# A change to a kernel

A Trainium2 kernel in raw Bass. Each change is traced through the code before it is run; then its result is given, and at the end why.

## The inputs

From the reference program:

~~~python
D_MODEL = 1024
BATCH = 1
SEQ = 1024
DEPTH = 1
DEC_BATCH = 1
DEC_SEQ = 32
PAST_LEN = 128
CHUNK = 64
HEAD_DIM = 64
CONV_DIM = 256
CONV_K = 3
FOX_HEADS = 8
FOX_DIM = FOX_HEADS * HEAD_DIM
MEM_HEADS = 4
MEM_DIM = MEM_HEADS * HEAD_DIM
N_MEM = 256
MIX_DIM = CONV_DIM + FOX_DIM + MEM_DIM
IN_COLS = 3 * CONV_DIM + 3 * FOX_DIM + FOX_HEADS + MEM_DIM
D_FF = 2816
Q_BLOCK = 128
EPS = 1e-6
F32 = jnp.float32
kernel_name = 'hybrid_streaming_conv_fox_memory_step'
_drawn_inputs = setup_inputs
def setup_inputs(seed: int = 0) -> dict:
    key = jax.random.key(seed)
    ks = jax.random.split(key, 32)
    def nrm(k, shape, scale=1.0):
        return jax.random.normal(k, shape, F32) * scale
    def gain(k, n):
        return 1.0 + 0.02 * jax.random.normal(k, (DEPTH, n), F32)
    return {
        'x_prompt': nrm(ks[0], (BATCH, SEQ, D_MODEL)),
        'x_sample': nrm(ks[1], (DEC_BATCH, DEC_SEQ, D_MODEL)),
        'cache_fox_k': nrm(ks[2], (DEPTH, DEC_BATCH, PAST_LEN, FOX_HEADS, HEAD_DIM)),
        'cache_fox_v': nrm(ks[3], (DEPTH, DEC_BATCH, PAST_LEN, FOX_HEADS, HEAD_DIM)),
        'cache_fox_logf': jax.nn.log_sigmoid(2.0 + nrm(ks[4], (DEPTH, DEC_BATCH, PAST_LEN, FOX_HEADS), 0.5)),
        'state_conv': nrm(ks[5], (DEPTH, DEC_BATCH, CONV_K - 1, CONV_DIM)),
        'cache_mem_k': nrm(ks[6], (DEPTH, DEC_BATCH, N_MEM, MEM_HEADS, HEAD_DIM)),
        'cache_mem_v': nrm(ks[7], (DEPTH, DEC_BATCH, N_MEM, MEM_HEADS, HEAD_DIM)),
        'mem_prompt': nrm(ks[8], (BATCH, N_MEM, D_MODEL)),
        'norm_ffn1': gain(ks[9], D_MODEL),
        'w_ffn1_gate': nrm(ks[10], (DEPTH, D_MODEL, D_FF), D_MODEL ** -0.5),
        'w_ffn1_up': nrm(ks[11], (DEPTH, D_MODEL, D_FF), D_MODEL ** -0.5),
        'w_ffn1_down': nrm(ks[12], (DEPTH, D_FF, D_MODEL), D_FF ** -0.5),
        'norm_mix': gain(ks[13], D_MODEL),
        'w_in': nrm(ks[14], (DEPTH, D_MODEL, IN_COLS), D_MODEL ** -0.5),
        'b_forget': 2.0 + nrm(ks[15], (DEPTH, FOX_HEADS), 0.5),
        'conv_w': nrm(ks[16], (DEPTH, CONV_K, CONV_DIM), CONV_K ** -0.5),
        'conv_b': nrm(ks[17], (DEPTH, CONV_DIM), 0.02),
        'q_norm_fox': gain(ks[18], HEAD_DIM),
        'k_norm_fox': gain(ks[19], HEAD_DIM),
        'q_norm_mem': gain(ks[20], HEAD_DIM),
        'k_norm_mem': gain(ks[21], HEAD_DIM),
        'norm_mem': gain(ks[22], D_MODEL),
        'w_mem_kv': nrm(ks[23], (DEPTH, D_MODEL, 2 * MEM_DIM), D_MODEL ** -0.5),
        'w_out': nrm(ks[24], (DEPTH, MIX_DIM, D_MODEL), MIX_DIM ** -0.5),
        'norm_ffn2': gain(ks[25], D_MODEL),
        'w_ffn2_gate': nrm(ks[26], (DEPTH, D_MODEL, D_FF), D_MODEL ** -0.5),
        'w_ffn2_up': nrm(ks[27], (DEPTH, D_MODEL, D_FF), D_MODEL ** -0.5),
        'w_ffn2_down': nrm(ks[28], (DEPTH, D_FF, D_MODEL), D_FF ** -0.5),
        'norm_final': gain(ks[29], D_MODEL),
    }
def setup_inputs(seed=0):
    import zlib
    import numpy as np
    out = dict(_drawn_inputs(seed))
    spreads = {}
    factors = {'cache_fox_logf': 33.176,
     'norm_ffn1': 4.687,
     'conv_b': 34.477,
     'q_norm_fox': 48.733,
     'k_norm_fox': 7.917,
     'q_norm_mem': 8.0,
     'k_norm_mem': 11.071,
     'norm_mem': 2.786,
     'norm_ffn2': 7.963,
     'norm_final': 8.569,
     'state_conv': 3.53}
    for name, (base, spread) in spreads.items():
        noise = np.random.default_rng([zlib.crc32(name.encode()), seed]).standard_normal(out[name].shape)
        drawn = base * np.exp(spread * noise) if base else spread * noise
        out[name] = __import__('jax').numpy.asarray(drawn.astype(out[name].dtype))
    for name, factor in factors.items():
        out[name] = (out[name] * factor).astype(out[name].dtype)
    return out
~~~

## The kernel

This version passes the check below. Parts that the changes do not touch are left out, as marked.

~~~python
import concourse.bass as bass
import concourse.mybir as mybir
from concourse.alu_op_type import AluOpType as ALU
from contextlib import ExitStack, nullcontext
F32 = mybir.dt.float32
F32R = mybir.dt.float32r
BF16 = mybir.dt.bfloat16
ACT = mybir.ActivationFunctionType
AX = mybir.AxisListType
P = 128
EPS = 1e-6
MASKED = -1e30
EXP_LN_SET = "natural_log_exp_and_others"
SILU_SET = "silu_and_others"
def hybrid_step(nc, i, o):
    D = i["x_prompt"].shape[2]
    SEQ = i["x_prompt"].shape[1]
    DEC = i["x_sample"].shape[1]
    PAST = i["cache_fox_k"].shape[2]
# ... lines 20 to 22 left out
    CONV = i["state_conv"].shape[3]
    FH = i["b_forget"].shape[1]
    FOX = FH * HD
    MEM = i["w_mem_kv"].shape[2] // 2
    T = SEQ + DEC
    KT = D // P
# ... lines 29 to 31 left out
    TILES = [(t * P, min(P, T - t * P)) for t in range((T + P - 1) // P)]
    NT = len(TILES)
    PT = SEQ // P
    NF = DFF // (2 * P)
    HALF, QC = T // 2, T // 4
    NI = 2 * NF
    KEYS = SEQ + PAST + DEC
# ... lines 39 to 44 left out
    with ctx:
        def sb(name, shape, dt=F32, scope=ctx):
            return scope.enter_context(nc.sbuf_tensor(name, shape, dt))
        def sem(name):
            return ctx.enter_context(nc.semaphore(name))
        PS = ctx.enter_context(nc.psum_tensor("banks", [P, 8 * 512], F32))
        def bank(b, n, rows=P):
            return PS[0:rows, 512 * b:512 * b + n]
        raw = sb("w_raw", [P, 4, KT * P])
        ps = ExitStack()
        sb("beside_memory", [P, 3, KT * P], F32, ps)
        memtok1 = sb("mem_by_token", [P, D], F32, ps)
# ... lines 57 to 59 left out
        whi = sb("w_hi", [P, 4, KT * P], F32R)
        wlo = sb("w_lo", [P, 4, KT * P], F32R)
        ident = sb("ident", [P, P])
# ... lines 63 to 80 left out
        HH, HL = (HH0, HH1), (HL0, HL1)
# ... lines 82 to 84 left out
        SS = sb("w_sums", [P, 4, 4 * P], F32, g1)
# ... lines 86 to 96 left out
        VO = sb("v_and_ones", [P, NT + 1, PAIR, P], F32, ax)
# ... lines 98 to 114 left out
        hh = sb("h_hi", [P, KT, T], F32R, ms_)
        hl = sb("h_lo", [P, KT, T], F32R, ms_)
# ... lines 117 to 135 left out
        pastl = sb("past_logf", [P, FH], F32, cs)
# ... lines 137 to 149 left out
        FL = sb("logf_rows", [FH, KEYS], F32, fs)
        FC = sb("F_rows", [FH, KEYS], F32, fs)
        FN = sb("minusF_rows", [FH, KEYS], F32, fs)
# ... lines 153 to 168 left out
        memtok = [raw[:, 3, :], memtok1[:, :]]
# ... lines 170 to 188 left out
        fg = semaphores("forget", "wloaded wsplit proj dve act past turned copied stored")
        W = semaphores("w_mixer", "loaded hi lo")
        CONVS = semaphores("conv", "proj stored state_loaded act dve")
        A = semaphores("att", "ck_loaded cv_loaded minusF_loaded proj squares sums rough nrm vcopied cturned past khi kdve "
                       "qhi qlo tturned tcopied scores smax mturned mcopied keyed expd pv rough_sum mixed stored")
        s_init = sem("attention_constants")
# ... lines 195 to 197 left out
        mp = semaphores("memprep", "loaded scaled act dve turned hi lo")
        fin = semaphores("final", "turned dve act gain stored_a stored_b stored_c")
        row_stored = (fin["stored_a"], fin["stored_b"], fin["stored_c"])
        ITER = {"conv": CONV // P, "fox": FOX // P, "mem": MEM // P}
# ... lines 202 to 212 left out
        def split3(eng, out, w_hi, w_lo, x_hi, x_lo, first, last, added=False):
# ... lines 214 to 219 left out
        PBANK = {"fox": [0, 1, 2, 3, 4, 5, 0, 1, 2], "mem": [0, 1, 2, 3, 4]}
# ... lines 221 to 252 left out
        def key_blocks(kind):
# ... lines 254 to 260 left out
            if kind == "fox":
                ends = [(SEQ, PAST, PT + 1, False), (SEQ + PAST, DEC, PT, True)]
            else:
                ends = [(NMEM + P * e, P, 2 + e, False) for e in range(2)]
            for x, at in enumerate(SAMPLE_AT[kind]):
                j, e = x % 2, x // 2
                kc, kr, vo, diag = ends[e]
                r.insert(n + at, (j, kc, kr, vo, SEQ, DEC, (7, 0)[j], 0, e == 0, e == 1, diag))
            return r
        BLOCKS = {k: key_blocks(k) for k in ("fox", "mem")}
        PARTS = {k: [(n, u[0], u[6], DEC if u[4] == SEQ else 512, 512 * (u[4] // 512))
                     for n, u in enumerate(BLOCKS[k]) if u[9]] for k in BLOCKS}
        HOOK = {"fox": [[t] for t in range(PT)], "mem": [[0, 1], [2, 3], [4, 5], [6, 7]]}
        TURN2 = {"fox": (9, 10), "mem": (3, 3)}
        SBANK = [2, 3, 6]
# ... lines 276 to 281 left out
        NTT = {k: len(TT[k]) for k in TT}
        NB = {k: len(BLOCKS[k]) for k in BLOCKS}
        NSTORED = {"fox": 96, "mem": 48}
        def upto(counts, g):
# ... lines 286 to 291 stand in the diff
        MBANK = 0
        POOL_SUMS = [(0, 1), (0, 1), (1,)]
        def sums_before(n, c):
            return 3 * sum(x < c for x in POOL_SUMS[n])
        TOK_BANK = [3, 4, 5, 7]
        OBANK = [0, 1, 2, 3, 4, 5, 6, 7]
        GSLOT = [0, 1, 2, 3, 4, 5, 6]
        USLOT = [7, 8, 9, 3, 4, 5, 6]
        CHAIN = [0, 1, 2, 0, 1, 2, 1]
# ... lines 301 to 311 left out
        def products(n):
            r = []
            for u in range(NU * n, NU * n + NU):
                zs = RUNS[u][2]
                for which in ("gate", "up"):
                    for x, z in enumerate(zs):
# ... lines 318 to 335 left out
        DBANK = [6, 7, 0, 1, 2, 3, 4, 5]
# ... lines 337 to 341 left out
        def _(sp):
            def load_x(c):
                for t in XG[c]:
                    s, n = TILES[t]
                    src = xp[s:s + n, :] if t < PT else xsm[:, :]
# ... lines 347 to 457 left out
            def load_mixer(v):
                kind, it = MIXER[v]
                src = {"conv": [(w_in, U0), (w_in, C0), (w_in, B0)], "fox": [(w_in, Q0), (w_in, K0), (w_in, V0)],
# ... lines 461 to 511 left out
            def store_tokens(g):
                kind, it = ATTEND[g]
                nt = PT if kind == "fox" else 2
                c = it * P
                last = NTT["fox"] // 2 if kind == "fox" else 1
                sp.wait_ge(A["tcopied"], upto(NTT, g) + last)
                dst = o[f"{kind}_k_prompt"][0, 0].rearrange("(t p) h d -> p t (h d)", p=P)
                sp.dma_start(dst[:, :, c:c + P], ktok[:, 0:nt, :]).then_inc(A["stored"], 16)
                if kind == "fox":
                    dst = o["fox_k_sample"][0, 0].rearrange("p h d -> p (h d)")
                    sp.dma_start(dst[:, c:c + P], ktok[0:DEC, PT, :]).then_inc(A["stored"], 16)
                sp.wait_ge(A["tcopied"], upto(NTT, g + 1))
                dst = o[f"{kind}_v_prompt"][0, 0].rearrange("(t p) h d -> p t (h d)", p=P)
                for j in range(PAIR):
                    sp.dma_start(dst[:, :, c + HD * j:c + HD * j + HD], VO[:, 0:nt, j, half_rows(j)])\
                      .then_inc(A["stored"], 16)
                    if kind == "fox":
                        sample = o["fox_v_sample"][0, 0].rearrange("p h d -> p (h d)")
                        sp.dma_start(sample[:, c + HD * j:c + HD * j + HD], VO[0:DEC, PT, j, half_rows(j)])\
                          .then_inc(A["stored"], 16)
            def load_w_out(b):
                sp.dma_start(raw[:, b % 4, :], w_out[b * P:(b + 1) * P, :]).then_inc(OUT[f"loaded{b % 4}"], 16)
            mem_rows = i["mem_prompt"][0].rearrange("(t p) d -> p t d", p=P)
            sp.wait_ge(FFN["wd_lo"], 4 * NF)
            sp.wait_ge(FFN["down_done"], 4 * NF)
            for t in range(2):
                sp.dma_start(memtok[t], mem_rows[:, t, :]).then_inc(mp["loaded"], 16)
            sp.wait_ge(fg["proj"], 3)
            sp.wait_ge(s_xkeep, 16)
            load_cached(0)
            sp.wait_ge(fg["dve"], 10)
            sp.dma_start(negF_rows, FN[:, :]).then_inc(fg["stored"], 16)
            sp.wait_ge(fg["stored"], 16)
            sp.wait_ge(fg["turned"], 1)
            load_minusF(0)
            sp.wait_ge(fg["copied"], 5)
            with nc.allow_non_contiguous_dma(reason="8 columns"):
                sp.dma_start(o["fox_logf_prompt"][0, 0].rearrange("(t p) h -> p t h", p=P), ltok[:, 0:PT, :])\
                  .then_inc(fg["stored"], 16)
                sp.dma_start(o["fox_logf_sample"][0, 0], ltok[0:DEC, PT, :]).then_inc(fg["stored"], 16)
            for g, (kind, it) in enumerate(ATTEND):
                v = ITER["conv"] + g
                if g + 1 < NG:
                    load_mixer(v + 1)
                else:
                    sp.wait_ge(W["lo"], 3 * len(MIXER))
                    for b in range(4):
# ... lines 559 to 566 left out
            sp.wait_ge(A["proj"], upto(NPROJ, NG))
            sp.wait_ge(MIX["stored"], 16 * (KT - 1))
            for b in range(3):
                sp.dma_start(mst[:, b, :], mix_rows[b]).then_inc(MIX[f"loaded{b}"], 16)
# ... lines 571 to 573 left out
            for b in range(3, 7):
                sp.wait_ge(MIX["lo"], b - 2)
                sp.dma_start(mst[:, b % 3, :], mix_rows[b]).then_inc(MIX[f"loaded{b % 3}"], 16)
# ... lines 577 to 591 left out
            sp.dma_start(raw[:, 3, :], i["norm_final"].broadcast_to((P, D))).then_inc(fin["gain"], 16)
            for t in range(NT):
# ... lines 594 to 596 left out
                sp.dma_start(dst, raw[0:n, t % 3, :]).then_inc(row_stored[t % 3], 16)
            for n, done in enumerate(row_stored):
                sp.wait_ge(done, 16 * len(range(n, NT, 3)))
            sp.wait_ge(CONVS["stored"], 32 * ITER["conv"])
            sp.wait_ge(fg["stored"], 48)
        @block.gpsimd
        def _(pool):
            pool.memset(ident[:, :], 0.0).then_inc(s_const, 1)
# ... lines 605 to 614 left out
            for m in (ident, identb):
# ... lines 616 to 619 left out
            def norm_sums(n, c):
# ... lines 621 to 623 left out
                for st, half in enumerate((4, 2)):
# ... lines 625 to 632 left out
            def ffn(n):
                f = FFN
                for g, (z, dh) in enumerate(GROUPS):
                    for p in range(NF):
                        e = 4 * NF * n + NF * g + p
                        pool.wait_ge(f["wd_hi"], e + 1)
                        pool.tensor_tensor(wlo[:, e % 4, :], raw[:, e % 4, :], whi[:, e % 4, :].bitcast(F32), ALU.subtract)\
                            .then_inc(f["wd_lo"], 1)
# ... lines 641 to 647 stand in the diff
                    w_lo(it, b)
            def split_in(v):
                if MIXER[v - 1][0] == "conv":
                    pool.wait_ge(CONVS["proj"], 9 * v)
                else:
                    pool.wait_ge(A["proj"], upto(NPROJ, v - ITER["conv"]))
# ... lines 654 to 660 stand in the diff
                norm_sums(1, c)
            pool.wait_ge(NORM[1]["lo"], 3 * KT)
            pool.memset(wfh[:, :, :].bitcast(F32), 0.0).then_inc(fg["wsplit"], 1)
            pool.memset(wfl[:, :, :].bitcast(F32), 0.0).then_inc(fg["wsplit"], 1)
# ... lines 665 to 668 left out
            pool.tensor_copy(wfh[:, :, 0:FH], wfr[:, :, :]).then_inc(fg["wsplit"], 1)
            pool.wait_ge(fg["wsplit"], 5)
            pool.tensor_tensor(wfl[:, :, 0:FH], wfr[:, :, :], wfh[:, :, 0:FH].bitcast(F32), ALU.subtract)\
# ... lines 672 to 674 left out
            pool.memset(KS2[:, :, :].bitcast(F32), 0.0).then_inc(s_init, 1)
            pool.memset(Q2[:, :, :].bitcast(F32), 0.0).then_inc(s_init, 1)
            for j in range(PAIR):
                pool.memset(VO[:, :, j, half_rows(1 - j)], 1.0).then_inc(s_init, 1)
            pool.wait_ge(s_init, 4)
            for j in range(PAIR):
                pool.memset(KS2[HD * (1 - j):HD * (1 - j) + 1, j, :].bitcast(F32), 1.0).then_inc(s_init, 1)
            pool.wait_ge(s_init, 6)
            split_in(ITER["conv"])
            pool.wait_ge(CONVS["stored"], 32 * ITER["conv"])
            pool.memset(mcol[:, :], 0.0).then_inc(s_init, 1)
            for v in range(ITER["conv"] + 1, len(MIXER)):
                if v == len(MIXER) - ITER["mem"] + 1:
                    for h in range(2):
                        pool.wait_ge(mp["hi"], h + 1)
                        ks = slice(4 * h, 4 * h + 4)
                        pool.tensor_tensor(meml[:, ks, :], memf[h], memh[:, ks, :].bitcast(F32), ALU.subtract)\
                            .then_inc(mp["lo"], 1)
                split_in(v)
            for b in range(KT):
                pool.wait_ge(OUT["hi"], b + 1)
# ... lines 696 to 700 left out
        def _(act):
            def x_copy(t):
                s, n = TILES[t]
                for h in range(2 if t in XG[2] else 1):
                    act.wait_ge(x0["turned"], 2 * t + h + 1)
                    act.activation(xT[:, 4 * h:4 * h + 4, s:s + n],
                                   bank(XBANK[t] + h, 512).rearrange("p (k n) -> p k n", k=4)[:, :, 0:n],
                                   ACT.Copy).then_inc(x0["copied_hi" if h else "copied_lo"], 1)
# ... lines 709 to 738 left out
            def part_hi(which, u, part):
# ... lines 740 to 743 left out
                if part in (1, 3):
                    act.wait_ge(f[f"{which}_sums"], 4 * u + (3 if part == 1 else 4))
                    src = SS[:, 0:2, :] if part == 1 else SS[:, 2:4, :]
                else:
                    act.wait_ge(f[f"{which}_loaded"], 32 * u + 32)
                    at = before + {0: 0, 2: 1, 4: 3}[part]
                    src = r[:, at:at + 1, :]
# ... lines 751 to 874 left out
            def x_ready(c):
                act.wait_ge(x0["copied_lo"], 5 if c < 2 else NT)
                act.wait_ge(x0["copied_hi"], 5 if c < 2 else NT)
            ffn(0, x_ready, lambda: None, lambda: None)
            nc.scalar.preload_act_table_set(EXP_LN_SET)
            def conv_hi(it, b):
# ... lines 881 to 889 stand in the diff
            def conv_step(it):
                L = CONVS
                for p, (s, w, sh, c) in enumerate(CPIECES):
                    col = s - CHUNKS[c][0] + 512 * cbank(it, 3 * c)
                    act.wait_ge(L["proj"], 9 * it + 3 * c + 1)
                    act.activation(cu[:, s:s + w], PS[:, col:col + w], ACT.Copy).then_inc(L["act"], 1)
# ... lines 896 to 903 stand in the diff
            def forget_log():
                act.wait_ge(fg["dve"], 4)
                act.activation(fe[:, :], fe[:, :], ACT.Exp, scale=-1.0).then_inc(fg["act"], 1)
                act.wait_ge(fg["act"], 1)
                act.activation(fe[:, :], fe[:, :], ACT.Ln, bias=onec[0:FH, 0:1]).then_inc(fg["act"], 1)
            def w_out_hi(b):
                act.wait_ge(OUT[f"loaded{b % 4}"], 16 * (b // 4) + 16)
                if b < 4:
                    act.wait_ge(A["proj"], upto(NPROJ, NG))
                    act.activation(whi[:, b, :], raw[:, b, :], ACT.Copy).then_inc(OUT["hi"], 1)
                else:
                    act.wait_ge(A["pv"], upto(NB, NG))
                    act.activation(woh[:, b - 4, :], raw[:, b - 4, :], ACT.Copy).then_inc(OUT["hi"], 1)
            def mix_hi(b):
                if b < KT - 1:
                    act.wait_ge(MIX[f"loaded{b % 3}"], 16 * (b // 3) + 16)
                    src = mst[:, b % 3, :]
                else:
                    act.wait_ge(A["mixed"], 18 * NG)
                    src = mixf[:, :]
                act.activation(hh[:, b, :], src, ACT.Copy).then_inc(MIX["hi"], 1)
            def attend(g):
                kind, it = ATTEND[g]
                proj0, sq0, nrm0, tt0, b0 = (upto(n, g) for n in (NPROJ, NSQ, NRM, NTT, NB))
                def head_rough(m):
# ... lines 929 to 931 left out
                    rough(A["rough"], 2 * n, bank(6 + m % 2, w), hr0[:, m % 2, 0:w])
                def past_keys():
# ... lines 934 to 936 left out
                    act.activation(kT[:, at:at + n], bank(0, n), ACT.Copy).then_inc(A["past"], 1)
                def k_hi():
                    act.wait_ge(A["past"], g + 1)
# ... lines 940 to 950 left out
                def tokens(q):
# ... lines 952 to 954 left out
                    src = bank(b, nt * P, n).rearrange("p (t n) -> p t n", t=nt)
                    if what == "k":
                        act.activation(ktok[0:n, t0:t0 + nt, :], src, ACT.Copy).then_inc(A["tcopied"], 1)
                        return
                    for j in range(PAIR):
                        mm = act.activation(VO[0:n, t0:t0 + nt, j, half_rows(j)], src[:, :, half_rows(j)], ACT.Copy)
                    mm.then_inc(A["tcopied"], 1)
                def maxima(x):
                    act.wait_ge(A["mturned"], 5 * g + x + 1)
                    if x == 0:
                        act.activation(Q2[HD:HD + 1, 0, SEQ:T], PS[HD:HD + 1, 512 * 2:512 * 2 + DEC], ACT.Copy,
                                       scale=-1.0)
                        act.activation(Q2[0:1, 1, SEQ:T], PS[0:1, 512 * 2 + DEC:512 * 2 + 2 * DEC], ACT.Copy,
# ... lines 968 to 971 left out
                    act.activation(Q2[r:r + 1, j, 512 * h:512 * h + 512], PS[r:r + 1, 512 * b:512 * b + 512], ACT.Copy,
                                   scale=-1.0).then_inc(A["mcopied"], 1)
                def exps(n):
# ... lines 975 to 979 left out
                    src = bank(SBANK[n % 3], w, kr)
                    if kind == "fox":
                        act.activation(dst, src, ACT.Exp, bias=Ftok[0:kr, vo, it * PAIR + j:it * PAIR + j + 1])\
                            .then_inc(A["expd"], 1)
                    else:
                        act.activation(dst, src, ACT.Exp).then_inc(A["expd"], 1)
                def sum_rough(x):
# ... lines 987 to 989 left out
                    act.wait_ge(A["mixed"], 18 * g + 3 * x)
                    at = 2 * (6 * g + x)
                    act.activation(lr[r, 0:w], bank(b, w)[r], ACT.Ln).then_inc(A["rough_sum"], 1)
# ... lines 993 to 999 stand in the diff
                    if what == "v":
                        act.activation(vT[:, s:s + w], bank(PBANK[kind][n], w), ACT.Copy).then_inc(A["vcopied"], 1)
                    else:
                        m = NORMED[kind].index(n)
                        if m >= 2:
                            act.wait_ge(A["sums"], sq0 + m - 1)
                        act.activation(hsq[:, m % 2, 0:w], bank(PBANK[kind][n], w), ACT.Square)\
# ... lines 1007 to 1014 stand in the diff
                        for h in range(2):
# ... lines 1016 to 1021 stand in the diff
                        act.wait_ge(A["stored"], upto(NSTORED, g))
                        tokens(0)
                    if kind == "fox" and n == 8:
# ... lines 1025 to 1037 left out
                if g == 0:
                    act.wait_ge(fg["copied"], 5)
# ... lines 1040 to 1055 left out
            for g in range(NG):
                if ATTEND[g] == ("mem", 0):
                    act.wait_ge(mp["loaded"], 32)
                    for t in range(2):
                        if t:
                            act.wait_ge(mp["act"], t)
                        act.activation(memsq[:, :], memtok[t], ACT.Square, accum_out=tiny[:, t:t + 1]).then_inc(mp["act"], 1)
                    act.wait_ge(mp["dve"], 1)
# ... lines 1064 to 1081 left out
        def _(dve):
# ... lines 1083 to 1349 left out
            def forget_sums():
                dve.wait_ge(fg["act"], 2)
                for a, b, n in ((0, 0, SEQ), (SEQ + PAST, SEQ, DEC)):
                    dve.scalar_tensor_tensor(FL[:, a:a + n], fz[:, b:b + n], 0.0, fe[:, b:b + n],
                                             ALU.min, ALU.subtract).then_inc(fg["dve"], 1)
                dve.wait_ge(fg["dve"], 7)
                for a, n in ((0, SEQ), (SEQ, PAST + DEC)):
                    dve.tensor_tensor_scan(FC[:, a:a + n], fone[:, 0:n], FL[:, a:a + n], 0.0, ALU.mult, ALU.add)\
                       .then_inc(fg["dve"], 1)
# ... lines 1359 to 1365 stand in the diff
                dve.tensor_copy(ltok[0:DEC, PT, :], PS[0:DEC, c0 + PT * FH:c0 + NT * FH]).then_inc(fg["copied"], 1)
                c0 += 80
                dve.tensor_copy(Ftok[:, 0:PT, :], PS[:, c0:c0 + PT * FH].rearrange("p (t h) -> p t h", h=FH))\
                   .then_inc(fg["copied"], 1)
                dve.tensor_copy(Ftok[0:DEC, PT, :], PS[0:DEC, c0 + PT * FH:c0 + NT * FH]).then_inc(fg["copied"], 1)
                dve.tensor_copy(Ftok[:, NT, :], PS[:, c0 + NT * FH:c0 + NT * FH + FH]).then_inc(fg["copied"], 1)
            def conv_step(it):
                L = CONVS
                for p, (s, w, sh, c) in enumerate(CPIECES):
                    base = 16 * it + 4 * p
                    def proj(which):
                        b = 512 * cbank(it, 3 * c + which) + s - CHUNKS[c][0]
                        return PS[:, b:b + w]
                    dve.wait_ge(L["proj"], 9 * it + 3 * c + 3)
# ... lines 1380 to 1387 left out
                    dve.tensor_tensor(cin[:, s + sh + 2:s + sh + 2 + w], cu[:, s:s + w], proj(1), ALU.mult)\
# ... lines 1389 to 1396 left out
                    dve.tensor_tensor(mixf[:, s:s + w], cacc[:, s:s + w], proj(2), ALU.mult).then_inc(L["dve"], 1)
            for it in range(ITER["conv"]):
                conv_step(it)
            for c, (s, w) in enumerate(CHUNKS):
                dve.wait_ge(fg["proj"], c + 1)
                dve.tensor_scalar(fz[:, s:s + w], bank(5 + c, w, FH), bfor[:, 0:1], None, ALU.add).then_inc(fg["dve"], 1)
# ... lines 1403 to 1409 stand in the diff
                    b = 512 * TOK_BANK[k // 2] + NMEM * (k % 2)
                    ins = dve.tensor_scalar(memf[k // 4][:, k % 4, :], PS[:, b:b + NMEM], gain[:, 3, k:k + 1], None,
                                            ALU.mult)
                    if k in (3, 7):
                        ins.then_inc(mp["dve"], 1)
            def mix_lo(b):
                src = mst[:, b % 3, :] if b < KT - 1 else mixf[:, :]
                dve.wait_ge(MIX["hi"], b + 1)
                dve.tensor_tensor(hl[:, b, :], src, hh[:, b, :].bitcast(F32), ALU.subtract).then_inc(MIX["lo"], 1)
            def attend(g):
# ... lines 1420 to 1424 left out
                def normed(m):
# ... lines 1426 to 1431 left out
                    rstd(A["nrm"], at, bank(6 + m % 2, w), hr0[:, m % 2, 0:w], hr[:, 0:w])
                    for what, c0, p0, pn in pieces(kind, n):
                        b = 512 * PBANK[kind][n] + p0
                        dve.scalar_tensor_tensor(dst[what][:, c0:c0 + pn], PS[:, b:b + pn], gains[what],
                                                 hr[:, p0:p0 + pn], ALU.mult, ALU.mult).then_inc(A["nrm"], 1)
                def k_twice():
                    dve.wait_ge(A["past"], g + 1)
# ... lines 1439 to 1442 left out
                def k_lo():
                    for j in range(PAIR):
                        dve.wait_ge(A["khi"], 2 * g + j + 1)
                        r = half_rows(j)
                        dve.tensor_tensor(KS2[r, j, 0:KEND[kind]], kT[r, 0:KEND[kind]],
                                          KS1[r, j, 0:KEND[kind]].bitcast(F32), ALU.subtract).then_inc(A["kdve"], 1)
                def q_lo(c):
                    s, w = CHUNKS[c]
                    for j in range(PAIR):
                        dve.wait_ge(A["qhi"], 12 * g + 4 * c + j + 1)
                        r = half_rows(j)
                        dve.tensor_tensor(Q1[half_rows(1 - j), j, s:s + w], qT[r, s:s + w],
                                          Q1[r, j, s:s + w].bitcast(F32), ALU.subtract).then_inc(A["qlo"], 1)
                def smax(n):
# ... lines 1457 to 1462 left out
                    if kind == "fox":
                        if 18 * g + n:
                            dve.wait_ge(A["smax"], 18 * g + n)
                        dve.tensor_tensor_reduce(junk[0:rows, 0:w], PS[0:rows, b:b + w], nF[0:rows, j, k0:k0 + w], 1.0,
                                                 -3e38, ALU.add, ALU.max, m).then_inc(A["smax"], 1)
                    else:
                        dve.reduce_max(m, PS[0:rows, b:b + w], axis=AX.X).then_inc(A["smax"], 1)
                def mixed(x):
# ... lines 1471 to 1475 left out
                    dve.tensor_tensor(lt[l, 0:w], PS[l, b:b + w], lr[l, 0:w], ALU.mult).then_inc(A["mixed"], 1)
                    dve.wait_ge(A["mixed"], at + 1)
                    dve.scalar_tensor_tensor(lt[r, 0:w], lt[l, 0:w], -2.0, lr[l, 0:w], ALU.add, ALU.mult)\
                       .then_inc(A["mixed"], 1)
                    dve.wait_ge(A["mixed"], at + 2)
                    if x == 0:
                        dve.wait_ge(MIX["stored"], 16 * (ITER["conv"] + g))
# ... lines 1483 to 1493 stand in the diff
                    if 1 <= m < 3:
                        q_lo(m - 1)
                    if m == 3:
                        q_lo(2)
# ... lines 1498 to 1504 stand in the diff
                    smax(n)
                for x in range(6):
                    mixed(x)
                    if g == NG - 1 and x < 4:
                        mix_lo(x)
            for g in range(NG):
                if ATTEND[g] == ("mem", 0):
                    dve.wait_ge(mp["act"], 2)
                    dve.tensor_scalar(tiny[:, 2:4], tiny[:, 0:2], 1.0 / D, None, ALU.mult).then_inc(mp["dve"], 1)
                    dve.wait_ge(mp["act"], 4)
                    rstd(mp["dve"], 1, tiny[:, 2:4], tiny[:, 14:16], tiny[:, 12:14])
                    for t in range(2):
                        dve.tensor_scalar(memtok[t], memtok[t], tiny[:, 12 + t:13 + t], None, ALU.mult)\
                           .then_inc(mp["scaled"], 1)
# ... lines 1519 to 1522 left out
            for m in range(3 * KT):
# ... lines 1524 to 1526 left out
                dve.tensor_tensor(xT[:, d, s:s + w], xT[:, d, s:s + w], bank(OBANK[d], w), ALU.add)\
# ... lines 1528 to 1530 left out
            for t in range(NT):
# ... lines 1532 to 1550 left out
        def _(pe):
            pe.wait_ge(s_const, 12)
            def x_turn(t):
# ... lines 1554 to 1559 left out
                for k in range(KT):
                    b = 512 * (XBANK[t] + k // 4) + P * (k % 4)
                    mm = pe.transpose(PS[:, b:b + n], x_tokens(t, n)[:, k * P:(k + 1) * P], ident[0:n, 0:n])
                    if k % 4 == 3:
                        mm.then_inc(x0["turned"], 1)
            def norm_mean(n, c):
                w = CHUNKS[c][1]
                if c not in POOL_SUMS[n]:
                    pe.wait_ge(NORM[n]["squares"], c + 1)
                    for k in range(KT):
                        mm = pe.matmul(bank(MBANK + c, w), onesD[:, :], nsq[:, k, 0:w], start=k == 0,
# ... lines 1571 to 1575 left out
            def product(b, block, x_hi, x_lo, s, w, fresh=None):
                for k in range(KT):
                    if fresh:
                        n, c = fresh
                        pe.wait_ge(NORM[n]["lo"], KT * c + k + 1)
                    ks = slice(k * P, (k + 1) * P)
                    mm = split3(pe, bank(b, w), whi[:, block, ks], wlo[:, block, ks], x_hi[:, k, s:s + w],
                                x_lo[:, k, s:s + w], k == 0, k == KT - 1)
                return mm
            def half_mean(n, c):
# ... lines 1586 to 1588 left out
                for k in range(KT):
                    mm = pe.matmul(bank(4 + c, QC), onesD[:, :], q[:, k, :], start=k == 0, stop=k == KT - 1)
# ... lines 1591 to 1595 left out
            def pair_product(n, which, u, s, z, b0, by_block):
# ... lines 1597 to 1612 left out
                def part(q, kk):
# ... lines 1614 to 1616 left out
                    mm = split3(pe, bank(b0 + CHAIN[q], QC), w_hi[:, 0, ks], w_lo[:, 0, ks], HH[z][:, q, kk, :],
# ... lines 1618 to 1630 left out
            def down_group(n, g):
                f = FFN
                z, dh = GROUPS[g]
                for p in range(NF):
# ... lines 1635 to 1639 left out
                    for j in range(2):
                        for x in range(8):
# ... lines 1642 to 1654 left out
                            mm = split3(pe, bank(DBANK[x], QC), whi[:, e % 4, ws], wlo[:, e % 4, ws],
                                        a[:, 0, j, QC * c:QC * c + QC], a[:, 1, j, QC * c:QC * c + QC], first, last)
                            if last and x < 7:
                                mm.then_inc(f["down_out"], 1)
                    mm.then_inc(f["down_done"], 1)
            def ffn(n):
                for w, (which, u, s, z, b0, first, last) in enumerate(PRODUCTS[n]):
# ... lines 1662 to 1672 left out
            pe.wait_ge(x0["copied_lo"], NT)
            pe.wait_ge(x0["copied_hi"], NT)
            ffn(0)
            def forget_gates():
                pe.wait_ge(fg["wsplit"], 6)
                for c, (s, w) in enumerate(CHUNKS):
                    consumed(ITER["conv"] - 1, c + 1)
                    for k in range(KT):
                        mm = split3(pe, bank(5 + c, w), wfh[:, k, :], wfl[:, k, :], hh[:, k, s:s + w],
# ... lines 1682 to 1689 stand in the diff
                if b == 0:
                    pe.wait_ge(CONVS["act"], 8 * it + 2 * p + 1)
                else:
                    pe.wait_ge(CONVS["dve"], 16 * it + 4 * p + (1 if b == 1 else 4))
            for it in range(ITER["conv"]):
                for c, (s, w) in enumerate(CHUNKS):
# ... lines 1696 to 1700 left out
                    for b in range(3):
                        if it == 0 and b == 1 and c == 0:
                            norm_mean(1, 1)
                        q = 3 * c + b
                        if c == 0:
                            pe.wait_ge(W["lo"], 3 * it + b + 1)
                        if it == 0 and q in (5, 6):
# ... lines 1708 to 1714 stand in the diff
                pe.wait_ge(mp["scaled"], 2)
                for k in range(KT):
                    for t in range(2):
                        b = 512 * TOK_BANK[k // 2] + NMEM * (k % 2) + t * P
                        mm = pe.transpose(PS[:, b:b + P], memtok[t][:, k * P:(k + 1) * P], ident[:, :])
                    if k % 2:
                        mm.then_inc(mp["turned"], 1)
            def attend(g):
                kind, it = ATTEND[g]
                proj0, sq0, nrm0, tt0, b0 = (upto(n, g) for n in (NPROJ, NSQ, NRM, NTT, NB))
                v = ITER["conv"] + g
# ... lines 1726 to 1731 stand in the diff
                    elif g and m == 1:
                        pe.wait_ge(A["mixed"], 18 * (g - 1) + 9)
                    pe.matmul(bank(6 + m % 2, w), onesH[:, :], hsq[:, m % 2, 0:w], start=True, stop=True)\
                      .then_inc(A["sums"], 1)
                def turn_past():
                    pe.wait_ge(A["ck_loaded"], 16 * g + 16)
                    pe.wait_ge(A["nrm"], nrm0 + nrm_count(kind, 0))
                    for t in range(1 if kind == "fox" else 2):
                        mm = pe.transpose(PS[:, t * P:t * P + P], ck[:, t, :], ident[:, :])
                    mm.then_inc(A["cturned"], 1)
                def bank_free(n):
                    b = PBANK[kind][n]
                    if b in PBANK[kind][:n]:
                        pe.wait_ge(A["nrm"], nrm0 + nrm_count(kind, PBANK[kind].index(b)))
                        if b == 0:
# ... lines 1747 to 1755 stand in the diff
                        pe.wait_ge(A["nrm"], nrm0 + NRM["mem"])
                        pe.wait_ge(A["vcopied"], upto(NV, g + 1))
                    elif what == "k":
                        pe.wait_ge(A["nrm"], nrm0 + NRM["fox"])
                    else:
                        pe.wait_ge(A["vcopied"], upto(NV, g) + (2 if t0 == 0 else 3))
                        if t0 == 8:
                            pe.wait_ge(A["tcopied"], tt0 + 1)
                            if g == 0:
                                pe.wait_ge(fg["copied"], 5)
                    for t in range(nt):
                        n = tile_rows(kind, t0 + t)
                        mm = pe.transpose(PS[0:n, 512 * b + t * P:512 * b + t * P + P], tok_source(kind, what, t0 + t),
                                          ident[:, :])
                    mm.then_inc(A["tturned"], 1)
                def scores(n):
# ... lines 1772 to 1775 left out
                    if n == 0:
# ... lines 1777 to 1781 left out
                        if g == 0:
                            pe.wait_ge(s_init, 7)
                    elif n == 1:
                        pe.wait_ge(A["tcopied"], tt0 + (3 if kind == "fox" else 2))
                    else:
                        pe.wait_ge(A["smax"], 18 * g + (n - 1 if n < 10 else n))
                    for c in range(0, w, 512):
                        cw = min(512, w - c)
                        diag = kind == "fox" and c + cw == w
                        mm = pe.matmul(PS[0:rows, base + c:base + c + cw], Q1[:, j, s:s + rows],
                                       KS1[:, j, k0 + c:k0 + c + cw], start=True, stop=not diag)
                        if diag:
                            mm = pe.matmul(PS[0:rows, base + w - rows:base + w], identb[0:rows, 0:rows],
                                           maskb[0:rows, 0:rows], start=False, stop=True)
                    mm.then_inc(A["scores"], 1)
# ... lines 1797 to 1804 left out
                def turn_four(j, h):
# ... lines 1806 to 1809 left out
                    elif h:
                        pe.wait_ge(A["tcopied"], tt0 + NTT[kind])
                    else:
                        pe.wait_ge(A["mcopied"], 5 * g + 1)
                    for t in range(4):
                        mm = turn_max(2 + PT * j + 4 * h + t, (2, 3, 7, 7)[2 * j + h], t * P)
                    mm.then_inc(A["mturned"], 1)
                def keyed(n):
# ... lines 1818 to 1821 left out
                    elif n == len(FULL[kind]):
# ... lines 1823 to 1826 left out
                    dst = PS[0:kr, at:at + w]
                    pe.matmul(dst, KS1[:, j, kc:kc + kr], Q1[:, j, q0:q0 + w], start=True, stop=False)
                    mm = pe.matmul(dst, KS2[:, j, kc:kc + kr], Q2[:, j, q0:q0 + w], start=False, stop=not diag)
                    if diag:
                        mm = pe.matmul(PS[0:kr, at:at + kr], maskb[0:kr, 0:kr], identb[0:kr, 0:kr], start=False, stop=True)
                    mm.then_inc(A["keyed"], 1)
                def weigh(n):
                    j, kc, kr, vo, q0, w, ob, oc, first, last, diag = BLOCKS[kind][n]
                    pe.wait_ge(A["expd"], b0 + n + 1)
                    if n == 0:
                        pe.wait_ge(A["tcopied"], tt0 + NTT[kind])
                    if q0 == SEQ and first:
# ... lines 1839 to 1841 left out
                    pe.matmul(PS[:, 512 * ob + oc:512 * ob + oc + w], VO[0:kr, vo, j, :], PRT[0:kr, (b0 + n) % 4, 0:w],
                              start=first, stop=last, skip_group_check=True).then_inc(A["pv"], 1)
                for n, (what, b, c) in enumerate(PROJ[kind]):
                    s, w = span(kind, n)
                    pe.wait_ge(W["lo"], 3 * v + b + 1)
                    bank_free(n)
                    xh, xl = x.get((kind, what), (hh, hl))
                    if (kind, it) == ("mem", 0) and n == 3:
# ... lines 1850 to 1860 stand in the diff
                    if kind == "fox" and n == 7:
                        turn_tokens(0)
# ... lines 1863 to 1877 stand in the diff
                scores(0)
                scores(1)
                if kind == "fox":
                    turn_tokens(3)
# ... lines 1882 to 1890 left out
                turn_max(1, 2, DEC).then_inc(A["mturned"], 1)
# ... lines 1892 to 1897 left out
                for n in range(NB[kind] + 2):
# ... lines 1899 to 1902 left out
                    if n < len(HOOK[kind]):
                        for t in HOOK[kind][n]:
                            scores(2 + PT + t)
# ... lines 1906 to 1910 left out
            for c, (s, w) in enumerate(CHUNKS):
                for ks in ((0, 1, 2, 3), (4, 5, 6), (7,)):
                    for d in range(KT):
# ... lines 1914 to 1917 left out
                        for k in ks:
# ... lines 1919 to 1923 left out
                            mm = split3(pe, bank(OBANK[d], w), h[:, k % 4, ds], l[:, k % 4, ds], hh[:, k, s:s + w],
# ... lines 1925 to 1932 left out
            for t in range(NT):
# ... lines 1934 to 1937 left out
                for k in range(KT):
                    b = 512 * (2 * (t % 2) + k // 4) + P * (k % 4)
                    mm = pe.transpose(PS[0:n, b:b + P], xT[:, k, s:s + n], ident[:, :])
# ... lines 1941 to 1968 left out
~~~

## The check

Each version is built for the chip and then run in the instruction-level simulator with its race detector on. The run must end, and the outputs must be finite and agree with the reference within bounds. A version can fail by a data race, a semaphore race, a deadlock, NaN or inf, wrong values, a read of memory that it has not written, or a refusal by the build. The simulator fills memory that was never written with NaN and refuses most reads of bytes that still belong to an earlier tile. The race detector takes semaphore waits and drains, with what follows from them, as order. Queue order serves between TensorE's matmuls and transposes, except in the row-tile case below; on another engine it does not order a compute instruction's write after an earlier compute instruction's read, whatever the distance. It also counts as data races, when nothing orders them, two engines on one PSUM bank and 32-partition quadrant, reads included; two matmuls from different row tiles of one tiling mode into one bank and quadrant; and two Pool instructions in which different Q7 cores both read or both write the same 16 partitions, the cores being counted from each operand's start partition. A wait on an engine's compute instruction covers its earlier compute instructions. Most reads of SBUF or PSUM bytes last written under another tensor's name are refused, padding included.

## Change 1, to the kernel above

~~~diff
--- before.py
+++ after.py
@@ -286,6 +286,8 @@
             return sum(counts[k] for k, _ in ATTEND[:g])
         def half_rows(j):
             return slice(HD * j, HD * j + HD)
+        def w_slot(v, b):
+            return (3 * v + b) % 4
         CPIECES = [(0, 384, 0, 0), (384, 384, 0, 1), (768, SEQ - 768, 0, 2), (SEQ, DEC, 2, 2)]
         def cbank(it, q):
             return (3 + q + 9 * it) % 8
@@ -641,7 +643,8 @@
             ffn(0)
             def w_lo(v, b):
                 pool.wait_ge(W["hi"], 3 * v + b + 1)
-                pool.tensor_tensor(wlo[:, b, :], raw[:, b, :], whi[:, b, :].bitcast(F32), ALU.subtract)\
+                s = w_slot(v, b)
+                pool.tensor_tensor(wlo[:, s, :], raw[:, b, :], whi[:, s, :].bitcast(F32), ALU.subtract)\
                     .then_inc(W["lo"], 1)
             def conv_lo(it):
                 for b in range(3):
@@ -654,7 +657,7 @@
                     pool.wait_ge(A["kdve"], 4 * (v - ITER["conv"]))
                 pool.wait_ge(W["loaded"], 48 * v + 48)
                 for b in range(3):
-                    pool.tensor_copy(whi[:, b, :], raw[:, b, :]).then_inc(W["hi"], 1)
+                    pool.tensor_copy(whi[:, w_slot(v, b), :], raw[:, b, :]).then_inc(W["hi"], 1)
                     w_lo(v, b)
             conv_lo(0)
             for c in range(2):
@@ -881,9 +884,9 @@
                 act.wait_ge(W["loaded"], 48 * it + 48)
                 if it == 0:
                     act.wait_ge(FFN["down_done"], 4 * NF - 3 + b)
-                else:
-                    act.wait_ge(CONVS["proj"], 9 * it - 2 + b)
-                act.activation(whi[:, b, :], raw[:, b, :], ACT.Copy).then_inc(W["hi"], 1)
+                elif b:
+                    act.wait_ge(CONVS["proj"], 9 * it - 3 + b)
+                act.activation(whi[:, w_slot(it, b), :], raw[:, b, :], ACT.Copy).then_inc(W["hi"], 1)
             for b in range(3):
                 conv_hi(0, b)
             norm(1, lambda c: act.wait_ge(FFN["resid"], 32 if c else 16))
@@ -896,8 +899,8 @@
                     act.wait_ge(L["dve"], 16 * it + 4 * p + 1)
                     act.activation(cacc[:, s:s + w], cin[:, s + sh + 2:s + sh + 2 + w], ACT.Identity,
                                    bias=cvw[:, 3, it:it + 1], scale=cvw[:, 2, it:it + 1]).then_inc(L["act"], 1)
-                    if it + 1 < ITER["conv"] and p >= 2:
-                        for b in ((), (), (0,), (1, 2))[p]:
+                    if it + 1 < ITER["conv"]:
+                        for b in ((0,), (), (1,), (2,))[p]:
                             conv_hi(it + 1, b)
             for it in range(ITER["conv"]):
                 conv_step(it)
@@ -993,7 +996,7 @@
                     act.wait_ge(A["rough_sum"], at + 1)
                     act.activation(lr[r, 0:w], lr[r, 0:w], ACT.Exp, scale=-1.0).then_inc(A["rough_sum"], 1)
                 if g == 0:
-                    act.wait_ge(s_init, 7)
+                    forget_log()
                 for n, (what, _, c) in enumerate(PROJ[kind]):
                     s, w = span(kind, n)
                     act.wait_ge(A["proj"], proj0 + n + 1)
@@ -1007,8 +1010,6 @@
                             .then_inc(A["squares"], 1)
                     for m in SUMS_AFTER[kind].get(n, []):
                         head_rough(m)
-                    if g == 0 and n == 1:
-                        forget_log()
                     if n == (4 if kind == "fox" else 3):
                         past_keys()
                     if kind == "mem" and it == 0 and n == 1:
@@ -1016,6 +1017,8 @@
                             act.wait_ge(mp["dve"], 5 + h)
                             act.activation(memh[:, 4 * h:4 * h + 4, :], memf[h], ACT.Copy).then_inc(mp["hi"], 1)
                     if n in (2, 3, 4):
+                        if g == 0:
+                            act.wait_ge(s_init, 6)
                         q_hi(n - 2)
                     if kind == "fox" and n == 7:
                         k_hi()
@@ -1359,7 +1362,7 @@
                 dve.wait_ge(fg["dve"], 9)
                 dve.tensor_scalar(FN[:, :], FC[:, :], -1.0, None, ALU.mult).then_inc(fg["dve"], 1)
             def forget_by_token():
-                c0 = 512 * 3 + 320
+                c0 = 512 * 5 + 320
                 dve.wait_ge(fg["turned"], 2)
                 dve.tensor_copy(ltok[:, 0:PT, :], PS[:, c0:c0 + PT * FH].rearrange("p (t h) -> p t h", h=FH))\
                    .then_inc(fg["copied"], 1)
@@ -1403,7 +1406,7 @@
             dve.wait_ge(fg["dve"], 3)
             dve.scalar_tensor_tensor(fe[:, :], fz[:, :], -1.0, fz[:, :], ALU.mult, ALU.max).then_inc(fg["dve"], 1)
             dve.wait_ge(fg["past"], 1)
-            dve.tensor_copy(FL[:, SEQ:SEQ + PAST], bank(0, PAST, FH)).then_inc(fg["dve"], 1)
+            dve.tensor_copy(FL[:, SEQ:SEQ + PAST], bank(1, PAST, FH)).then_inc(fg["dve"], 1)
             def memory_gain():
                 for k in range(KT):
                     dve.wait_ge(mp["turned"], k // 2 + 1)
@@ -1483,11 +1486,12 @@
                     dve.scalar_tensor_tensor(mixf[r, s:s + w], PS[r, b:b + w], -1.0, lt[r, 0:w], ALU.mult, ALU.mult)\
                        .then_inc(A["mixed"], 1)
                 if g == 0:
-                    dve.wait_ge(s_init, 7)
+                    forget_sums()
                 for m in range(NSQ[kind]):
                     normed(m)
                     if g == 0 and m == 1:
-                        forget_sums()
+                        forget_by_token()
+                        dve.wait_ge(s_init, 6)
                     if kind == "mem" and it == 0 and m == 0:
                         dve.wait_ge(MIX["stored"], 16 * (ITER["conv"] + g))
                         memory_gain()
@@ -1498,7 +1502,7 @@
                 k_twice()
                 k_lo()
                 if g == 0:
-                    forget_by_token()
+                    dve.wait_ge(s_init, 7)
                 if kind == "fox":
                     dve.wait_ge(A["minusF_loaded"], 32 * g + 32)
                 for n in range(18):
@@ -1682,8 +1686,8 @@
                                     hl[:, k, s:s + w], k == 0, k == KT - 1)
                     mm.then_inc(fg["proj"], 1)
                 pe.wait_ge(fg["wloaded"], 32)
-                consumed(ITER["conv"] - 1, 4)
-                pe.transpose(bank(0, PAST, FH), pastl[:, :], ident[:, :]).then_inc(fg["past"], 1)
+                consumed(ITER["conv"] - 1, 5)
+                pe.transpose(bank(1, PAST, FH), pastl[:, :], ident[:, :]).then_inc(fg["past"], 1)
             def consumed(it, q):
                 c, b = divmod(q, 3)
                 p = (0, 1, 3)[c]
@@ -1708,7 +1712,7 @@
                             pe.wait_ge(NORM[1]["dve"], 11 * (0, 2)[q - 5] + 3)
                         if 9 * it + q >= 8:
                             consumed(*divmod(9 * it + q - 8, 9))
-                        product(cbank(it, q), b, hh, hl, s, w, (1, c) if it == 0 and b == 0 else None)\
+                        product(cbank(it, q), w_slot(it, b), hh, hl, s, w, (1, c) if it == 0 and b == 0 else None)\
                             .then_inc(CONVS["proj"], 1)
             forget_gates()
             def turn_memory():
@@ -1726,6 +1730,8 @@
                 x = {("mem", "k"): (memh, meml), ("mem", "v"): (memh, meml)}
                 def head_sums(m):
                     w = span(kind, NORMED[kind][m])[1]
+                    if g == 0 and m < 2:
+                        pe.wait_ge(fg["dve"], 2 + m)
                     pe.wait_ge(A["squares"], sq0 + m + 1)
                     if m >= 2:
                         pe.wait_ge(A["nrm"], nrm0 + nrm_count(kind, m - 2))
@@ -1747,9 +1753,20 @@
                             pe.wait_ge(A["past"], g + 1)
                     elif g and b in (0, 1, 4, 5):
                         pe.wait_ge(A["mixed"], 18 * (g - 1) + {0: 12, 1: 6, 4: 15, 5: 18}[b])
-                    elif g == 0 and n == 0:
-                        pe.wait_ge(fg["dve"], 5)
-                        pe.wait_ge(CONVS["dve"], 16 * ITER["conv"])
+                    elif g == 0 and n < 5:
+                        consumed(ITER["conv"] - 1, 4 + n)
+                        if n == 1:
+                            pe.wait_ge(fg["dve"], 5)
+                    elif g == 0 and n == 5:
+                        pe.wait_ge(fg["copied"], 5)
+                def turn_forget():
+                    pe.wait_ge(fg["dve"], 10)
+                    for n, (src, at) in enumerate(((FL, 320), (FN, 400))):
+                        for t in range(NT + n):
+                            c0, w = (t * P, P) if t < PT else ((SEQ + PAST, DEC), (SEQ, PAST))[t - PT]
+                            b = 512 * 5 + at + t * FH
+                            mm = pe.transpose(PS[0:w, b:b + FH], src[:, c0:c0 + w], ident[0:FH, 0:FH])
+                        mm.then_inc(fg["turned"], 1)
                 def turn_tokens(q):
                     what, t0, nt, b = TT[kind][q]
                     if kind == "mem":
@@ -1850,11 +1867,13 @@
                         pe.wait_ge(mp["lo"], 2)
                     if (kind, it) == ("mem", 0) and n in (2, 3):
                         pe.wait_ge(mp["dve"], 6)
-                    product(PBANK[kind][n], b, xh, xl, s, w).then_inc(A["proj"], 1)
+                    product(PBANK[kind][n], w_slot(v, b), xh, xl, s, w).then_inc(A["proj"], 1)
                     for m in SUMS_AFTER[kind].get(n, []):
                         head_sums(m)
                     if n == (4 if kind == "fox" else 3):
                         turn_past()
+                    if g == 0 and n == 1:
+                        turn_forget()
                     if (kind, it) == ("mem", 0) and n == 1:
                         pe.wait_ge(A["mixed"], 18 * g)
                         turn_memory()
@@ -1863,15 +1882,6 @@
                 if kind == "fox":
                     turn_tokens(1)
                     turn_tokens(2)
-                    if g == 0:
-                        pe.wait_ge(fg["dve"], 10)
-                        pe.wait_ge(A["tcopied"], 1)
-                        for n, (src, at) in enumerate(((FL, 320), (FN, 400))):
-                            for t in range(NT + n):
-                                c0, w = (t * P, P) if t < PT else ((SEQ + PAST, DEC), (SEQ, PAST))[t - PT]
-                                b = 512 * 3 + at + t * FH
-                                mm = pe.transpose(PS[0:w, b:b + FH], src[:, c0:c0 + w], ident[0:FH, 0:FH])
-                            mm.then_inc(fg["turned"], 1)
                 else:
                     turn_tokens(0)
                     turn_tokens(1)
~~~

### Trace

1. Hunks in order.
 - `w_slot(v, b)` = (3v+b)%4 is new.
 - Pool `w_lo` and `split_in` use that slot of `whi`/`wlo`; `raw` stays at b.
 - `conv_hi` has a new `CONVS["proj"]` wait and slot.
 - `conv_step` on ACT spreads `conv_hi` over p = 0, 2, 3.
 - `forget_log` moves to the head of ACT `attend(0)`, and ACT's `s_init` 7 becomes `s_init` 6 before `q_hi`.
 - Forget columns move from bank 3 to bank 5; the past transpose moves from bank 0 to bank 1.
 - DVE runs `forget_sums` first and `forget_by_token` at m = 1; its `s_init` 7 moves after `k_lo`.
 - PE products use `w_slot`; `head_sums` gets `fg["dve"]` waits; `bank_free` gets per-bank waits; `turn_forget` runs after n = 1.

2. Do writers and readers agree on slots? v=0 gives 0,1,2; v=1 gives 3,0,1; v=2 gives 2,3,0; v=7 gives 1,2,3. Writers use `w_slot(v, b)`, and the PE uses `w_slot(it, b)` or `w_slot(v, b)` with v = ITER["conv"]+g. The `raw` index stays b everywhere. They agree.

3. Is slot 3 free when `conv_hi(1,0)` writes it with no proj wait? Its last reader is FFN element 43 (NF = 11, e = 43). ACT has already passed `L["proj"]` >= 1 in the same `conv_step(0)`, and a PE wait covers the earlier FFN matmuls. Pool's `wlo` write of slot 3 waits `W["hi"]` 4, so it inherits that order.

4. Slot 0 for (1,1): the last reader is q = 6, which raises proj to 7. The wait is 9-3+1 = 7. Slot 1 for (1,2): last reader q = 7, proj 8, and the wait is 9-3+2 = 8. Both are exact. For it = 0 the waits 41+b match elements 40, 41, 42. From v = 2 on, Pool waits for every product of v-1 (proj 18, or `A["proj"]`) before writing, so any permutation of slots is safe. The w_out writes to `whi` wait for all of `A["proj"]`.

5. Could `conv_hi(1,0)` at p = 0 block? It needs `W["loaded"]` 96. The SP lines that issue that load are left out. Its `raw` slots are free once the v = 0 lows are done, and those depend only on `conv_hi(0,·)`, issued earlier. Nothing printed links the load to a later conv piece. `W["hi"]` takes 6 increments from ACT, and Pool's own follow its wait for 6, so no mixed wait arises.

6. Conv banks for it = 1 are (12+q)%8: 4,5,6,7,0,1,2,3,4. The past transpose in bank 1 follows q = 5, and it waits `consumed(1,5)`, that is dve 24. DVE reads `bank(1, PAST, FH)`, raising `fg["dve"]` to 5, which n = 1 awaits.

7. `bank_free` for g = 0. n = 0, bank 0: q = 4, dve 21. n = 1, bank 1: q = 5, dve 24. n = 2, bank 2: q = 6, act 8+6+1 = 15, the first ACT increment of p = 3, which follows the p = 2 read as well. n = 3, bank 3: q = 7, dve 29. n = 4, bank 4: q = 8, dve 32. Each bank is matched with its last reader.

8. Banks 6 and 7 hold forget chunks 1 and 2. DVE reads them as `fg["dve"]` 2 and 3. `head_sums(0)` waits 2 and `head_sums(1)` waits 3. Good.

9. Bank 5: forget chunk 0 was read at `fg["dve"]` 1, and `turn_forget` waits 10. Its columns are 320 to 392 (9 tiles of 8) and 400 to 480 (10 of 8), inside 512. DVE reads from 512*5+320, then c0+80 = 400. Product n = 5 waits `fg["copied"]` 5, after all copies. Each transpose is complete in itself, so bit clearing by a later one does no harm.

10. Is there a cycle? `forget_sums` needs `fg["act"]` 2. `forget_log` needs `fg["dve"]` 4, issued earlier by DVE. Count 10 needs no attend product, so `turn_forget` proceeds. `copied` 5 comes after `normed(1)`, which needs PE `head_sums(1)` and ACT `head_rough(1)`. `SUMS_AFTER` is left out. However, ACT's `q_hi(1)` at n = 3 consumes chunk 1's normalised q, so the passing order must already place that work by n = 3, before n = 5. No cycle appears.

11. `s_init` 6: Pool reaches it before `split_in(2)`, so ACT's wait at n = 2 cannot block. It precedes the ACT writes to Q2 and VO. DVE's wait at m = 1 stands before `q_lo(0)` and `k_lo`, the latter overwriting memset KS2. `s_init` 7 follows `split_in(2)` and `CONVS["stored"]` 64. DVE takes it before `smax`, the writer of `mcol`, and the PE takes it at `scores(0)`.

12. Does early work reuse conv memory? ACT's first attend write follows `fg["dve"]` 4, which comes after all conv DVE work, and DVE's writes follow `fg["act"]` 2, after all conv ACT work. Engine accesses are ordered. What loses cover is the order after the conv store DMAs, among others for `vT`, `hsq`, `ltok`, `Ftok`, and also the minusF load, since `fg["turned"]` 1 no longer follows `s_init` 7. Whether any of these lies over a stored conv buffer is set by left-out allocation lines. The printed lines show no overlap. FL and FN stayed live through the old attend projections, so the new earlier reads are not overwritten.

13. SP's wait for `turned` 1 still follows the FL transposes, and `stored` 16 still follows the FN store. The `ltok` store waits `copied` 5. The changed operands are Copy, tensor_tensor, matmul and transpose forms already used; no GpSimd operand is in PSUM.

14. Forecast: the riskiest new access is the transpose plus product reuse of bank 5, closed by `pe.wait_ge(fg["copied"], 5)` at n = 5. The next is `whi` slot 0 in conv 1, closed by proj 7. A race with a conv store through hidden overlap is the remaining doubt. A pass is expected.

Verdict before the run: it passes the check (chance of passing: 72 in 100).

### Result

The version failed with a data race.

~~~text
RaceCondition: Single-core race (core 0)
WRITE(mem_by_token) without proper synchronization with prior op READ(w_hi) which is Pool instruction #89, but this WRITE is only synchronized with Pool instructions through #79. The current op is SDMA packets on HWDGE queue of SP (qSPDynamicHW) engines 0,1,2,3,4,5,6,7,8,9,10,11,12,13,14,15 (#218 on engine 0).
Prior Instruction I-1170 :  PL TensorTensor wait:S[w_mixer_hi]>=8 out=[dt.float32r@w_lo_set+3072:[[4096, 128], [1, 1024]]] in=[dt.float32@w_raw_set+1024:[[4096, 128], [1, 1024]], dt.float32@w_hi_set+3072:[[4096, 128], [1, 1024]]] op=AluOpType.subtract  update:S[w_mixer_lo]++1
Current Instruction I-472 :  SP DMACopy out=[dt.float32@mem_by_token_set:[[1024, 128], [1, 1024]]] in=[dt.float32@in_mem_prompt_set+131072:[[1024, 128], [1, 1024]]] queue=qSPDynamicHW mode=Copy oob_is_err=True cce_op=AluOpType.bypass single_packet=False ant_dge_precooked=True  update:S[memprep_loaded]+=16
~~~

## Trying a fix

Pool #89 waits `W["hi"]` 8, so v=2, b=1. It reads `raw` slot 1 and `whi` slot 3 (offset 3072). The current instruction is SP's load of `memtok[1]`, which is `mem_by_token`. That tensor was allocated after `beside_memory`'s three blocks, likely in a scope closed before `whi`, so it lies on `whi` slot 3. The old kernel kept mixer weights in slots 0 to 2. `w_slot` puts them in slot 3 for v=1, 2, 3, 5, 6 and 7, while the tokens must survive until `turn_memory`. A wait alone cannot protect them: v=6 fills slot 3 before that turn. Rotation therefore has to stop after conv, where `split_in` waits for all earlier products anyway. The conv (1,0) use of slot 3 must also finish before the load.

~~~diff
--- before.py
+++ after.py
@@ -288,5 +288,5 @@
             return slice(HD * j, HD * j + HD)
         def w_slot(v, b):
-            return (3 * v + b) % 4
+            return (3 * v + b) % 4 if v < ITER["conv"] else b
         CPIECES = [(0, 384, 0, 0), (384, 384, 0, 1), (768, SEQ - 768, 0, 2), (SEQ, DEC, 2, 2)]
         def cbank(it, q):
@@ -535,4 +535,5 @@
                 sp.dma_start(raw[:, b % 4, :], w_out[b * P:(b + 1) * P, :]).then_inc(OUT[f"loaded{b % 4}"], 16)
             mem_rows = i["mem_prompt"][0].rearrange("(t p) d -> p t d", p=P)
+            sp.wait_ge(CONVS["proj"], 9 * ITER["conv"])
             sp.wait_ge(FFN["wd_lo"], 4 * NF)
             sp.wait_ge(FFN["down_done"], 4 * NF)
~~~

Only conv (1,0) now uses `whi` slot 3. Its last product is q=6, count 16, and SP waits for 18; the PE's wait for `W["lo"]` 4 also carries Pool's read and ACT's write. The wait adds no cycle, since SP waits for `fg["proj"]` 3 soon afterwards, and the third mixer load must already be issued. The remaining risk is a fault hidden until now, in left-out buffers or in the earlier forget work. Chance of passing: 70 in 100.

The patched version passed the check.

The pass shows that the two hunks together remove the reported race: `v=2` no longer touches slot 3. The lines that close the scope `ps` are left out, but the message itself shows that `mem_by_token` shares bytes with slot 3 of `whi`. Neither hunk was run alone, and the patched version was not run on a chip. It cures the fault; the added wait gives no new order, since SP has already waited for `CONVS["dve"]` 32 in its conv loop, which DVE reaches after its own wait for `CONVS["proj"]` 18, and `memtok[0]` in `raw` needs no such wait either. Slot rotation from v = 2 on is given up. On "v=6 fills slot 3 before that turn": no printed wait orders the two; it may. On "Only conv (1,0) now uses `whi` slot 3": that holds among the input projections of the mixer; `w_out_hi(3)` writes the slot too, after its wait for all of `A["proj"]` and so after the turn.

## Why change 1 failed

The check decides: two accesses to the same bytes, one of them a write, need an order. Before the change the mixer left that slot idle, so the early load needed no wait on it. A chip would be harmed by the code's own order: Pool fills the slot for v = 3 and v = 5 after the load is issued and before the tokens are used for ("mem", 0). That effect was not run.

The trace in hindsight. Step 3 asked "Is slot 3 free when `conv_hi(1,0)` writes it" and looked backward, to the FFN. Step 4 then claimed "any permutation of slots is safe", counting the products as the users of the slots until the w_out writes. Neither looked for another name on those bytes.

`memtok = [raw[:, 3, :], memtok1[:, :]]`, the three-slot pad `beside_memory` and the separate scope `ps`, opened just before `whi`, together point at slot 3. The SP load into `memtok[t]`, whose two waits placed just before it name only the FFN, shows when the slot is taken. Evaluating 3v+b at v = 2, 3 and 5 gives slot 3 at b = 1, 2 and 0.

Step 12 raised overlaps for conv buffers and left the weight slots out; the two accesses that step 14 named as riskiest were sound. The patched version keeps the slot and proj counts of step 4 for conv and the bank counts of steps 6 to 9, and they hold on recount.

To carry over. When a change makes a loop use a buffer slot that it formerly left idle, list everything parked in that slot, including tensors from an earlier scope laid out to match its offset, and check each load into them against every new write and read.
